# A change to a kernel

A Trainium2 kernel in Tile. Each change is traced through the code before it is run; then its result is given, and at the end why.

## The inputs

From the reference program:

~~~python
D_MODEL = 1024
BATCH = 1
SEQ = 2048
DEPTH = 1
HEAD_DIM = 64
SB_HEADS = 8
SB_WIDTH = SB_HEADS * HEAD_DIM
DIFF_HEADS = 4
DIFF_QK_WIDTH = DIFF_HEADS * 2 * HEAD_DIM
DIFF_V_DIM = 2 * HEAD_DIM
DIFF_WIDTH = DIFF_HEADS * DIFF_V_DIM
BLOCK_Q = 128
NORM_EPS = 1e-6
SPLIT_SIZES = (SB_WIDTH, SB_WIDTH, SB_WIDTH, SB_WIDTH,
               DIFF_QK_WIDTH, DIFF_QK_WIDTH, DIFF_WIDTH, DIFF_WIDTH,
               D_MODEL, D_MODEL)
IN_COLS = sum(SPLIT_SIZES)
kernel_name = "stickbreak_diffattn_gated_hybrid"
_drawn_inputs = setup_inputs
def setup_inputs(seed: int = 0) -> dict:
    key = jax.random.key(seed)
    ks = jax.random.split(key, 14)
    f32 = jnp.float32
    nrm = lambda k, shape, s: jax.random.normal(k, shape, f32) * s
    return {
        "x": nrm(ks[0], (BATCH, SEQ, D_MODEL), 1.0),
        "pre_norm_g": 1.0 + nrm(ks[1], (DEPTH, D_MODEL), 0.02),
        "w_in": nrm(ks[2], (DEPTH, D_MODEL, IN_COLS), D_MODEL ** -0.5),
        "b_gate": nrm(ks[3], (DEPTH, 2 * D_MODEL), 0.02),
        "lambda_q1": nrm(ks[4], (DEPTH, HEAD_DIM), 0.1),
        "lambda_k1": nrm(ks[5], (DEPTH, HEAD_DIM), 0.1),
        "lambda_q2": nrm(ks[6], (DEPTH, HEAD_DIM), 0.1),
        "lambda_k2": nrm(ks[7], (DEPTH, HEAD_DIM), 0.1),
        "subln_g": 1.0 + nrm(ks[8], (DEPTH, DIFF_V_DIM), 0.02),
        "w_o_sb": nrm(ks[9], (DEPTH, SB_WIDTH, D_MODEL), SB_WIDTH ** -0.5),
        "w_o_diff": nrm(ks[10], (DEPTH, DIFF_WIDTH, D_MODEL), DIFF_WIDTH ** -0.5),
        "w_out": nrm(ks[11], (DEPTH, D_MODEL, D_MODEL), D_MODEL ** -0.5),
        "post_norm_g": 1.0 + nrm(ks[12], (DEPTH, D_MODEL), 0.02),
    }
def setup_inputs(seed=0):
    import zlib
    import numpy as np
    out = dict(_drawn_inputs(seed))
    spreads = {}
    factors = {'b_gate': 8.0,
     'lambda_k1': 3.14,
     'lambda_q2': 3.304,
     'subln_g': 4.951,
     'post_norm_g': 4.086}
    for name, (base, spread) in spreads.items():
        noise = np.random.default_rng([zlib.crc32(name.encode()), seed]).standard_normal(out[name].shape)
        drawn = base * np.exp(spread * noise) if base else spread * noise
        out[name] = __import__('jax').numpy.asarray(drawn.astype(out[name].dtype))
    for name, factor in factors.items():
        out[name] = (out[name] * factor).astype(out[name].dtype)
    return out
~~~

## The kernel

This version passes the check below.

~~~python
from contextlib import ExitStack
import concourse.bass as bass
import concourse.tile as tile
from concourse import mybir
from concourse.masks import make_identity
from concourse._compat import with_exitstack
F32 = mybir.dt.float32
F32R = mybir.dt.float32r
BF16 = mybir.dt.bfloat16
I32 = mybir.dt.int32
AF = mybir.ActivationFunctionType
ALU = mybir.AluOpType
AX = mybir.AxisListType
PSUM = bass.MemoryType.PSUM
DRAM = bass.MemoryType.DRAM
P = 128
S = 2048
DM = 1024
NC = DM // P
HALF = 1024
CH = 512
CQ = 256
NPAIR = 4
NDIFF = 4
EPS = 1e-6
LATER = 50
LATER_AV = 200
LEAD = 1
SIDES = ((2, 2, 2, 2, 2, 2, 2, 6), (2, 2, 2, 2, 2, 2, 2, 6))
SCALE = 0.125
LAMBDA_INIT = 0.2
SLOPES = [2.0 ** (-8.0 * (h + 1) / NDIFF) for h in range(NDIFF)]
BIG = 1e30
OFF = dict(sb_q=0, sb_k=512, sb_v=1024, sb_z=1536, df_q=2048, df_k=2560, df_v=3072, df_z=3584, g=4096)
def key_chunks(L):
    out, c = [], 0
    while L - c > 0:
        rest = L - c
        w = min(CH, rest)
        if CH < rest < CH + 256:
            w = rest - 256
        out.append((c, w))
        c += w
    return out
@with_exitstack
def hybrid_layer(ctx: ExitStack, tc: tile.TileContext, x, pre_g, w_in, b_gate, lq1, lk1, lq2, lk2, subln_g, w_o_sb, w_o_df, w_out, post_g, out):
    nc = tc.nc
    x2, out2, w2 = x[0], out[0], w_in[0]
    const = ctx.enter_context(tc.tile_pool(name="const", bufs=1))
    dram = ctx.enter_context(tc.tile_pool(name="dram", bufs=1, space=DRAM))
    hpool = ctx.enter_context(tc.tile_pool(name="hpool", bufs=2))
    small = ctx.enter_context(tc.tile_pool(name="small", bufs=4))
    psS = ctx.enter_context(tc.tile_pool(name="psS", bufs=3, space=PSUM))
    psT = ctx.enter_context(tc.tile_pool(name="psT", bufs=2, space=PSUM))
    psO = ctx.enter_context(tc.tile_pool(name="psO", bufs=1, space=PSUM))
    psP = ctx.enter_context(tc.tile_pool(name="psP", bufs=2, space=PSUM))
    ident = const.tile([P, P], F32, name="ident")
    make_identity(nc, ident)
    identb = const.tile([P, P], BF16, name="identb")
    nc.vector.tensor_copy(identb, ident)
    maskb = const.tile([P, P], BF16, name="maskb")
    nc.gpsimd.memset(maskb, 0.0)
    nc.gpsimd.affine_select(maskb, maskb, pattern=[[-1, P]], compare_op=ALU.is_gt, fill=-BIG, base=0, channel_multiplier=1)
    tc.cur_priority += 1000
    gpre = const.tile([P, NC], F32, name="gpre")
    bg = const.tile([P, 16], F32, name="bg")
    sg08 = const.tile([P, 1], F32, name="sg08")
    with nc.allow_non_contiguous_dma(reason="small vectors"):
        with tc.high_priority():
            nc.sync.dma_start(gpre, pre_g[0].rearrange("(c p) -> p c", p=P))
        nc.sync.dma_start(bg, b_gate[0].rearrange("(c p) -> p c", p=P))
        nc.sync.dma_start(sg08, subln_g[0].rearrange("(p o) -> p o", o=1))
    nc.vector.tensor_scalar_mul(sg08, sg08, 1.0 - LAMBDA_INIT)
    lv = const.tile([P, 4, 64], F32, name="lv")
    for i, a in enumerate((lq1, lk1, lq2, lk2)):
        nc.sync.dma_start(lv[:, i, :], a.to_broadcast((P, 64)))
    ls = const.tile([P, 8], F32, name="ls")
    lscr = const.tile([P, 64], F32, name="lscr")
    for i in range(2):
        nc.vector.tensor_tensor_reduce(lscr, lv[:, 2 * i, :], lv[:, 2 * i + 1, :], scale=1.0, scalar=0.0, op0=ALU.mult, op1=ALU.add, accum_out=ls[:, i:i + 1])
    nc.scalar.activation(ls[:, 2:4], ls[:, 0:2], AF.Sigmoid)
    nc.scalar.activation(ls[:, 4:6], ls[:, 0:2], AF.Sigmoid, scale=-1.0)
    nc.vector.reciprocal(ls[:, 4:6], ls[:, 4:6])
    nc.vector.tensor_mul(ls[:, 2:4], ls[:, 2:4], ls[:, 4:6])
    neglam = const.tile([P, 1], F32, name="neglam")
    nc.vector.tensor_sub(neglam, ls[:, 3:4], ls[:, 2:3])
    nc.vector.tensor_scalar_add(neglam, neglam, -LAMBDA_INIT)
    tc.cur_priority -= 1000
    k_dram = [dram.tile([P, HALF], F32R, name=f"k_dram{i}") for i in range(16)]
    v_dram = [dram.tile([P, 8, P], F32R, name=f"v_dram{i}") for i in range(8)]
    vd_dram = [dram.tile([P, 8, 2 * P], F32R, name=f"vd_dram{i}") for i in range(NDIFF)]
    zb_dram = [dram.tile([P, S], F32, name=f"zb_dram{i}") for i in range(NPAIR)]
    z_dram = [dram.tile([P, S], F32, name=f"z_dram{i}") for i in range(NDIFF)]
    g_dram = [dram.tile([P, S], F32, name=f"g_dram{i}") for i in range(16)]
    uh_dram = [dram.tile([P, S], F32R, name=f"uh_dram{i}") for i in range(8)]
    ul_dram = [dram.tile([P, S], F32R, name=f"ul_dram{i}") for i in range(8)]
    vcarry = const.tile([P, NPAIR], F32, name="vcarry")
    nc.vector.memset(vcarry, 0.0)
    def rsqrt(v, n, name):
        y = small.tile([P, 8], I32, name=f"{name}_y", tag="rs_y")[:, :n]
        t = small.tile([P, 8], F32, name=f"{name}_t", tag="rs_t")[:, :n]
        nc.vector.tensor_scalar(y, v.bitcast(I32), 1, None, ALU.logical_shift_right)
        nc.vector.tensor_scalar(y, y, -1.0, 1597463007.0, ALU.mult, ALU.add)
        yf = y.bitcast(F32)
        for _ in range(3):
            nc.vector.tensor_mul(t, yf, yf)
            nc.vector.scalar_tensor_tensor(t, t, -0.5, v, ALU.mult, ALU.mult)
            nc.vector.scalar_tensor_tensor(yf, t, 1.5, yf, ALU.add, ALU.mult)
        return yf
    class lane:
        def __init__(self, off):
            self.off = off
        def __enter__(self):
            tc.cur_priority = tc.cur_priority + self.off
        def __exit__(self, *e):
            tc.cur_priority = tc.cur_priority - self.off
    def copy(dst, src):
        nc.sync.dma_start(dst.bitcast(F32), src.bitcast(F32))
    def split_w(src, hi, lo, raw):
        nc.sync.dma_start(raw, src)
        nc.gpsimd.tensor_scalar(hi, raw, 1.0, 0.0, ALU.mult, ALU.add)
        nc.vector.tensor_sub(lo, raw, hi.bitcast(F32))
    early_w = {}
    def load_w(col, name):
        if col in early_w:
            return early_w.pop(col)
        hi = wpool.tile([P, 8, P], F32R, name=f"{name}_hi", tag="w_hi")
        lo = wpool.tile([P, 8, P], F32R, name=f"{name}_lo", tag="w_lo")
        src = w2[:, col:col + P].rearrange("(c p) n -> p c n", p=P)
        for k in range(2):
            cs = slice(4 * k, 4 * k + 4)
            split_w(src[:, cs, :], hi[:, cs, :], lo[:, cs, :], wpool.tile([P, 4, P], F32, name=f"{name}_raw{k}", tag="raw"))
        return hi, lo
    def mm3(ps, w, r, cs):
        n, last = 0, 3 * len(cs) - 1
        for c in cs:
            for a, b in ((w[0], r[0]), (w[0], r[1]), (w[1], r[0])):
                nc.tensor.matmul(ps, a[:, c, :], b[:, c, :], start=n == 0, stop=n == last)
                n += 1
    BUFS = {"K": 3, "V": 3, "Q": 8, "row": 4, "Th": 2, "Tl": 2, "vt": 1, "dv": 1, "zs": 3, "u": 2, "o": 1}
    apool = None
    def T(shape, dt, name, tag):
        return apool.tile(shape, dt, name=name, tag=tag, bufs=BUFS[tag])
    hT = {}
    def load_x(hf, gl, tags):
        t0 = hf * HALF + gl * CH
        ss = small.tile([P, 8], F32, name=f"xss_{hf}_{gl}", tag="xss")
        xs = []
        sqs = [T([P, CH], F32, f"xsq_{hf}_{gl}_{m}", ("vt", "dv")[m]) for m in range(2)]
        for r2 in range(2):
            xt = T([P, 2, DM], F32, f"x_{hf}_{gl}_{r2}", tags[r2])
            for k in range(2):
                r = 2 * r2 + k
                nc.sync.dma_start(xt[:, k, :], x2[t0 + r * P:t0 + (r + 1) * P, :])
                for m in range(2):
                    nc.scalar.activation(sqs[m], xt[:, k, m * CH:(m + 1) * CH], AF.Square, accum_out=ss[:, 4 * m + r:4 * m + r + 1])
                xs.append(xt[:, k, :])
        v = small.tile([P, 4], F32, name=f"xv_{hf}_{gl}", tag="xv")
        nc.vector.tensor_add(v, ss[:, 0:4], ss[:, 4:8])
        nc.vector.tensor_scalar(v, v, 1.0 / DM, EPS, ALU.mult, ALU.add)
        rstd = rsqrt(v, 4, f"xr_{hf}_{gl}")
        for r in range(4):
            nc.vector.tensor_scalar_mul(xs[r], xs[r], rstd[:, r:r + 1])
        return xs
    def build_h(hf, gl, xs):
        hh = hpool.tile([P, NC, CH], F32R, name=f"hh_{hf}_{gl}", tag="hh")
        hl = hpool.tile([P, NC, CH], F32R, name=f"hl_{hf}_{gl}", tag="hl")
        for c in range(NC):
            pool, tag = ((psP, "pj"), (psS, "S"))[c % 2]
            ps = pool.tile([P, CH], F32, name=f"hps_{hf}_{gl}_{c}", tag=tag)
            with lane(LATER):
                for r in range(4):
                    nc.tensor.transpose(ps[:, r * P:(r + 1) * P], xs[r][:, c * P:(c + 1) * P], ident)
            nc.scalar.activation(hh[:, c, :], ps, AF.Copy, scale=gpre[:, c:c + 1])
            nc.vector.scalar_tensor_tensor(hl[:, c, :], ps, gpre[:, c:c + 1], hh[:, c, :].bitcast(F32), ALU.mult, ALU.subtract)
        hT[hf, gl] = (hh, hl)
    def proj_ps(w, hf, gl, name):
        ps = psP.tile([P, CH], F32, name=name, tag="pj")
        with lane(LATER):
            mm3(ps, w, hT[hf, gl], range(NC))
        return ps
    def proj_k(st, col, hf, idx, name):
        w = load_w(col, f"{name}_w")
        ka = T([P, S], F32R, f"{name}_a", "K")
        kb = T([P, S], F32R, f"{name}_b", "K")
        st["K"] = ka, kb
        if hf:
            copy(ka[:, :HALF], k_dram[idx])
            copy(kb[:, :HALF], k_dram[idx + 1])
        for gl in range(2):
            ps = proj_ps(w, hf, gl, f"{name}_ps{gl}")
            cs = slice(hf * HALF + gl * CH, hf * HALF + (gl + 1) * CH)
            nc.scalar.activation(ka[0:64, cs], ps[0:64], AF.Copy)
            nc.vector.tensor_sub(ka[64:128, cs], ps[0:64], ka[0:64, cs].bitcast(F32))
            nc.scalar.activation(kb[64:128, cs], ps[64:128], AF.Copy)
            nc.vector.tensor_sub(kb[0:64, cs], ps[64:128], kb[64:128, cs].bitcast(F32))
            yield
        if not hf:
            copy(k_dram[idx], ka[:, :HALF])
            copy(k_dram[idx + 1], kb[:, :HALF])
    def proj_q(st, col, hf, scale, name):
        w = load_w(col, f"{name}_w")
        q = st["Q"] = [[None, None], [None, None]]
        for gl in range(2):
            ps = proj_ps(w, hf, gl, f"{name}_ps{gl}")
            q1s = [T([P, CH], F32R, f"{name}_1_{gl}_{hd}", "Q") for hd in range(2)]
            q2 = T([P, CH], F32R, f"{name}_2_{gl}", "Q")
            for hd in range(2):
                own, other = (slice(0, 64), slice(64, 128)) if hd == 0 else (slice(64, 128), slice(0, 64))
                q1 = q1s[hd]
                nc.scalar.activation(q1[own], ps[own], AF.Copy, scale=scale)
                if scale == 1.0:
                    nc.vector.tensor_sub(q2[own], ps[own], q1[own].bitcast(F32))
                else:
                    nc.vector.scalar_tensor_tensor(q2[own], ps[own], scale, q1[own].bitcast(F32), ALU.mult, ALU.subtract)
                copy(q1[other], q1[own])
                q[hd][gl] = (q1, q2[own])
            yield
    def proj_z(hf, gl, w, name):
        ps = proj_ps(w, hf, gl, name)
        sg = T([P, CH], F32, f"{name}_sg", "dv")
        nc.scalar.activation(sg, ps, AF.Sigmoid)
        zs = T([P, CH], F32, f"{name}_zs", "zs")
        nc.vector.tensor_mul(zs, ps, sg)
        return zs
    def side(hf):
        def z(d):
            w = load_w(OFF["df_z"] + d * P, f"zd{hf}{d}_w")
            for gl in range(2):
                t0 = hf * HALF + gl * CH
                zs = proj_z(hf, gl, w, f"zd{hf}{d}{gl}")
                nc.sync.dma_start(z_dram[d][:, t0:t0 + CH], zs)
                yield
        def g(k):
            w = load_w(OFF["g"] + k * P, f"g{hf}{k}_w")
            for gl in range(2):
                t0 = hf * HALF + gl * CH
                ps = proj_ps(w, hf, gl, f"g{hf}{k}{gl}")
                zs = T([P, CH], F32, f"g{hf}{k}{gl}_s", "zs")
                nc.scalar.activation(zs, ps, AF.Identity, bias=bg[:, k:k + 1])
                nc.sync.dma_start(g_dram[k][:, t0:t0 + CH], zs)
                yield
        return [z(d) for d in range(NDIFF)] + [g(k) for k in range(16)]
    def sb_project(p, hf):
        n = f"s{hf}{p}"
        st = {}
        def v():
            w = load_w(OFF["sb_v"] + p * P, f"{n}v_w")
            V = st["V"] = [T([P, 16, P], F32R, f"{n}v_{hd}", "V") for hd in range(2)]
            if hf:
                for hd in range(2):
                    copy(V[hd][:, 0:8, :], v_dram[2 * p + hd])
            for gl in range(2):
                ps = proj_ps(w, hf, gl, f"{n}v_ps{gl}")
                vt = T([P, CH], F32, f"{n}vt{gl}", "vt")
                nc.scalar.activation(vt, ps, AF.Copy)
                dv = T([P, CH], F32, f"{n}dv{gl}", "dv")
                nc.vector.tensor_sub(dv[:, 0:1], vcarry[:, p:p + 1], vt[:, 0:1])
                nc.vector.tensor_sub(dv[:, 1:], vt[:, 0:CH - 1], vt[:, 1:])
                nc.vector.tensor_copy(vcarry[:, p:p + 1], vt[:, CH - 1:])
                pt = psP.tile([P, 4, P], F32, name=f"{n}vps{gl}", tag="pj")
                with lane(LATER):
                    for b in range(4):
                        nc.tensor.transpose(pt[:, b, :], dv[:, b * P:(b + 1) * P], ident)
                b0 = hf * 8 + gl * 4
                for hd in range(2):
                    hi, lo = (slice(0, 64), slice(64, 128)) if hd == 0 else (slice(64, 128), slice(0, 64))
                    src = pt[:, :, hd * 64:(hd + 1) * 64]
                    nc.scalar.activation(V[hd][:, b0:b0 + 4, hi], src, AF.Copy)
                    nc.vector.tensor_sub(V[hd][:, b0:b0 + 4, lo], src, V[hd][:, b0:b0 + 4, hi].bitcast(F32))
                yield
            if not hf:
                for hd in range(2):
                    copy(v_dram[2 * p + hd], V[hd][:, 0:8, :])
        def z():
            w = load_w(OFF["sb_z"] + p * P, f"{n}z_w")
            for gl in range(2):
                t0 = hf * HALF + gl * CH
                zs = proj_z(hf, gl, w, f"{n}z{gl}")
                nc.sync.dma_start(zb_dram[p][:, t0:t0 + CH], zs)
                yield
        return [proj_q(st, OFF["sb_q"] + p * P, hf, 1.0, f"{n}q"), proj_k(st, OFF["sb_k"] + p * P, hf, 2 * p, f"{n}k"), v(), z()], st
    def store_u(u, idx, t0, name):
        uh = T([P, CH], F32R, f"{name}_uh", "Th")
        ul = T([P, CH], F32R, f"{name}_ul", "Tl")
        nc.scalar.activation(uh, u, AF.Copy)
        nc.vector.tensor_sub(ul, u, uh.bitcast(F32))
        copy(uh_dram[idx][:, t0:t0 + CH], uh)
        copy(ul_dram[idx][:, t0:t0 + CH], ul)
    def load_z(z, t0, name):
        zt = T([P, CH], F32, name, "zs")
        nc.sync.dma_start(zt, z[:, t0:t0 + CH])
        return zt
    def qk(ps, K, q, qs, c0, ww, hd, last=True):
        own = slice(64 * hd, 64 * hd + 64)
        nc.tensor.matmul(ps[:, :ww], q[0][:, qs], K[:, c0:c0 + ww], start=True, stop=False)
        nc.tensor.matmul(ps[:, :ww], q[1][:, qs], K[own, c0:c0 + ww], start=False, stop=last)
    def sb_group(p, hf, hd, gl, K, V, q, u):
        n = f"a{hf}{p}{hd}{gl}"
        G = 2 * hf + gl
        O = psO.tile([P, CH], F32, name=f"{n}_O", tag="O")
        prev = None
        for kc in range(G, -1, -1):
            R = T([P, 4, CH], F32, f"{n}_R{kc}", "row")
            for r in range(4):
                w = P * (r + 1) if kc == G else CH
                ww = max(w, 256)
                qs = slice(r * P, (r + 1) * P)
                ps = psS.tile([P, CH], F32, name=f"{n}_S{kc}{r}", tag="S")
                qk(ps, K, q, qs, kc * CH, ww, hd, kc != G)
                if kc == G:
                    nc.tensor.matmul(ps[:, qs], identb, maskb, start=False, stop=True)
                if r % 2 == 0:
                    bg_ = T([P, 4, CH], F32, f"{n}_b{kc}{r}", "row")
                b, g = bg_[:, 2 * (r % 2), :w], bg_[:, 2 * (r % 2) + 1, :w]
                nc.scalar.activation(b, ps[:, :w], AF.Sigmoid, scale=SCALE)
                nc.scalar.activation(g, ps[:, :w], AF.Sigmoid, scale=-SCALE)
                init = 0.0 if kc == G else prev[:, r, 0:1]
                nc.vector.tensor_tensor_scan(R[:, r, :w][:, ::-1], g[:, ::-1], b[:, ::-1], init, ALU.mult, ALU.subtract)
            prev = R
            for j in range(4):
                r0 = j if kc == G else 0
                pt = psT.tile([P, CH], F32, name=f"{n}_T{kc}{j}", tag="T")
                for r in range(r0, 4):
                    nc.tensor.transpose(pt[:, r * P:(r + 1) * P], R[:, r, j * P:(j + 1) * P], ident)
                hi = T([P, CH], F32R, f"{n}_h{kc}{j}", "Th")
                lo = T([P, CH], F32R, f"{n}_l{kc}{j}", "Tl")
                c0, m0 = r0 * P, min(r0 * P, 256)
                if m0 < c0:
                    nc.gpsimd.memset(hi[:, m0:c0].bitcast(F32), 0.0)
                    nc.gpsimd.memset(lo[:, m0:c0].bitcast(F32), 0.0)
                nc.scalar.activation(hi[:, c0:], pt[:, c0:], AF.Copy)
                nc.vector.tensor_sub(lo[:, c0:], pt[:, c0:], hi[:, c0:].bitcast(F32))
                lhs = V[:, kc * 4 + j, :]
                with lane(LATER_AV):
                    nc.tensor.matmul(O[:, m0:], lhs, hi[:, m0:], start=kc == G and j == 0, stop=False)
                    nc.tensor.matmul(O[:, m0:], lhs, lo[:, m0:], start=False, stop=kc == 0 and j == 3)
            yield 0.7 if kc == G else 1
        own, other = (slice(0, 64), slice(64, 128)) if hd == 0 else (slice(64, 128), slice(0, 64))
        nc.scalar.activation(u[own], O[other], AF.Copy)
        nc.vector.tensor_add(u[own], O[own], u[own])
    def sb_attend(p, hf, st):
        us = [T([P, CH], F32, f"u{hf}{p}{gl}", "u") for gl in range(2)]
        for hd in range(2):
            for gl in range(2):
                yield from sb_group(p, hf, hd, gl, st["K"][hd], st["V"][hd], st["Q"][hd][gl], us[gl])
        for gl in range(2):
            t0 = hf * HALF + gl * CH
            zt = load_z(zb_dram[p], t0, f"uz{hf}{p}{gl}")
            nc.vector.tensor_mul(us[gl], us[gl], zt)
            store_u(us[gl], p, t0, f"us{hf}{p}{gl}")
    def df_project(d, hf):
        n = f"d{hf}{d}"
        st = {}
        def v():
            w = load_w(OFF["df_v"] + d * P, f"{n}v_w")
            V = st["V"] = [None, None]
            if hf:
                V[0] = T([P, 8, 2 * P], F32R, f"{n}V0", "V")
                copy(V[0], vd_dram[d])
            V[hf] = T([P, 8, 2 * P], F32R, f"{n}V1", "V")
            for gl in range(2):
                ps = proj_ps(w, hf, gl, f"{n}v_ps{gl}")
                vt = T([P, CH], F32, f"{n}vt{gl}", "vt")
                nc.scalar.activation(vt, ps, AF.Copy)
                pt = psP.tile([P, 4, P], F32, name=f"{n}vps{gl}", tag="pj")
                with lane(LATER):
                    for b in range(4):
                        nc.tensor.transpose(pt[:, b, :], vt[:, b * P:(b + 1) * P], ident)
                bs = slice(gl * 4, gl * 4 + 4)
                nc.scalar.activation(V[hf][:, bs, 0:P], pt, AF.Copy)
                nc.vector.tensor_sub(V[hf][:, bs, P:2 * P], pt, V[hf][:, bs, 0:P].bitcast(F32))
                yield
            if not hf:
                copy(vd_dram[d], V[0])
        return [proj_q(st, OFF["df_q"] + d * P, hf, SCALE, f"{n}q"), proj_k(st, OFF["df_k"] + d * P, hf, 8 + 2 * d, f"{n}k"), v()], st
    def df_block(d, hf, ii, st, bm, o, ss, l1):
        n = f"f{hf}{d}"
        K, V, Q = st["K"], st["V"], st["Q"]
        i = 8 * hf + ii
        L = P * (i + 1)
        gl, qs = ii // 4, slice((ii % 4) * P, (ii % 4 + 1) * P)
        base = S - P - P * i
        rows = []
        l2 = small.tile([P, 1], F32, name=f"{n}_l2_{ii}", tag="dl2")
        for m in range(2):
            row = T([P, S], F32, f"{n}_row{m}_{ii}", "row")
            mx = small.tile([P, 8], F32, name=f"{n}_mx{m}_{ii}", tag="mx")
            ck = key_chunks(L)
            for ci, (c0, w) in enumerate(ck):
                ps = psS.tile([P, CH], F32, name=f"{n}_S{ii}{m}{ci}", tag="S")
                qk(ps, K[m], Q[m][gl], qs, c0, max(w, 256), m)
                nc.vector.tensor_tensor_reduce(row[:, c0:c0 + w], ps[:, :w], bm[:, base + c0:base + c0 + w], scale=1.0, scalar=-3e38, op0=ALU.add, op1=ALU.max, accum_out=mx[:, ci:ci + 1])
            nc.vector.tensor_reduce(mx[:, 7:8], mx[:, :len(ck)], axis=AX.X, op=ALU.max, negate=True)
            nc.scalar.activation(row[:, :L], row[:, :L], AF.Exp, bias=mx[:, 7:8], accum_out=l1[:, ii:ii + 1] if m == 0 else l2)
            rows.append(row)
        nc.vector.reciprocal(l2, l2)
        nc.vector.scalar_tensor_tensor(l2, l1[:, ii:ii + 1], l2, neglam, ALU.mult, ALU.mult)
        nc.vector.scalar_tensor_tensor(rows[0][:, :L], rows[1][:, :L], l2, rows[0][:, :L], ALU.mult, ALU.add)
        O = psO.tile([P, CH], F32, name=f"{n}_O{ii}", tag="O")
        for j0 in range(0, i + 1, 4):
            nb = min(4, i + 1 - j0)
            pt = psT.tile([P, CH], F32, name=f"{n}_T{ii}{j0}", tag="T")
            for b in range(nb):
                nc.tensor.transpose(pt[:, b * P:(b + 1) * P], rows[0][:, (j0 + b) * P:(j0 + b + 1) * P], ident)
            hi = T([P, CH], F32R, f"{n}_h{ii}{j0}", "Th")
            lo = T([P, CH], F32R, f"{n}_l{ii}{j0}", "Tl")
            nc.scalar.activation(hi[:, :nb * P], pt[:, :nb * P], AF.Copy)
            nc.vector.tensor_sub(lo[:, :nb * P], pt[:, :nb * P], hi[:, :nb * P].bitcast(F32))
            for b in range(nb):
                j = j0 + b
                rhs = V[j // 8][:, j % 8, :]
                nc.tensor.matmul(O[:, :2 * P], hi[:, b * P:(b + 1) * P], rhs, start=j == 0, stop=False)
                nc.tensor.matmul(O[:, :2 * P], lo[:, b * P:(b + 1) * P], rhs, start=False, stop=j == i)
        oo = o[:, ii % 4, :]
        nc.scalar.activation(oo, O[:, P:2 * P], AF.Copy)
        nc.vector.tensor_add(oo, O[:, 0:P], oo)
        sq = T([P, P], F32, f"{n}_sq{ii}", "vt")
        nc.vector.tensor_tensor_reduce(sq, oo, oo, scale=1.0, scalar=0.0, op0=ALU.mult, op1=ALU.add, accum_out=ss[:, ii:ii + 1])
    def df_attend(d, hf, st):
        n = f"f{hf}{d}"
        bm = T([P, S], F32, f"{n}_bm", "row")
        bi = bm.bitcast(I32)
        nc.gpsimd.iota(bi, pattern=[[1, S]], base=P - S, channel_multiplier=-1)
        nc.gpsimd.tensor_scalar(bm, bi, SLOPES[d], 0.0, ALU.mult, ALU.add)
        nc.gpsimd.affine_select(bm, bm, pattern=[[-1, S]], compare_op=ALU.is_ge, fill=-BIG, base=S - P, channel_multiplier=1)
        ss = small.tile([P, 8], F32, name=f"{n}_ss", tag="dss")
        l1 = small.tile([P, 8], F32, name=f"{n}_l1", tag="dl1")
        for gl in range(2):
            o = T([P, 4, P], F32, f"{n}_o{gl}", "o")
            for ii in range(4 * gl, 4 * gl + 4):
                df_block(d, hf, ii, st, bm, o, ss, l1)
                yield 8 * hf + ii + 1
            t0 = hf * HALF + gl * CH
            g4 = slice(4 * gl, 4 * gl + 4)
            v = small.tile([P, 4], F32, name=f"{n}_v{gl}", tag="dv_")
            nc.vector.tensor_mul(v, l1[:, g4], l1[:, g4])
            nc.vector.tensor_scalar_mul(v, v, EPS)
            nc.vector.scalar_tensor_tensor(v, ss[:, g4], 1.0 / P, v, ALU.mult, ALU.add)
            rstd = rsqrt(v, 4, f"{n}_r{gl}")
            pt = psT.tile([P, CH], F32, name=f"{n}_UT{gl}", tag="T")
            for b in range(4):
                nc.vector.tensor_scalar_mul(o[:, b, :], o[:, b, :], rstd[:, b:b + 1])
                nc.tensor.transpose(pt[:, b * P:(b + 1) * P], o[:, b, :], ident)
            u = T([P, CH], F32, f"{n}_u{gl}", "u")
            zt = load_z(z_dram[d], t0, f"{n}_z{gl}")
            nc.vector.scalar_tensor_tensor(u, pt, sg08, zt, ALU.mult, ALU.mult)
            store_u(u, 4 + d, t0, f"{n}us{gl}")
    def load_wo():
        tiles = []
        for m in range(2):
            lo = hpool.tile([P, NC, CH], F32R, name=f"wol{m}", tag="hl")
            hi = hpool.tile([P, NC, CH], F32R, name=f"woh{m}", tag="hh")
            cs = slice(m * CH, (m + 1) * CH)
            for c in range(NC):
                src = (w_o_sb, w_o_df)[c // 4][0][(c % 4) * P:(c % 4 + 1) * P, cs]
                split_w(src, hi[:, c, :], lo[:, c, :], T([P, CH], F32, f"wo_raw{m}{c}", "Q"))
            tiles.append((hi, lo))
        return tiles
    def load_wout():
        out_ = []
        for m in range(2):
            parts = [[], []]
            for k in range(2):
                tag = (("K", "V"), ("row", "row"))[m][k]
                lo = T([P, 4, CH], F32R, f"wtl{m}{k}", tag)
                hi = T([P, 4, CH], F32R, f"wth{m}{k}", tag)
                for c in range(4):
                    r = (4 * k + c) * P
                    split_w(w_out[0][r:r + P, m * CH:(m + 1) * CH], hi[:, c, :], lo[:, c, :], T([P, CH], F32, f"wt_raw{m}{k}{c}", "Q"))
                parts[0].append(hi)
                parts[1].append(lo)
            out_.append(parts)
        return out_
    def load_u(q):
        t0 = q * CQ
        uh = T([P, NC, CQ], F32R, f"uh{q}", "K")
        ul = T([P, NC, CQ], F32R, f"ul{q}", "V")
        for e in range(8):
            copy(uh[:, e, :], uh_dram[e][:, t0:t0 + CQ])
            copy(ul[:, e, :], ul_dram[e][:, t0:t0 + CQ])
        return uh, ul
    def merge(q, wo):
        U = load_u(q)
        t0 = q * CQ
        if q % 2:
            mh, ml = ([T([P, 2, CQ], F32R, f"m{q}{part}{k}", "Q") for k in range(4)] for part in range(2))
        else:
            mh, ml = ([wpool.tile([P, 4, CQ], F32R, name=f"m{q}{part}{k}", tag=("w_hi", "w_lo")[part]) for k in range(2)] for part in range(2))
        mh, ml = ([t[:, c, :] for t in ts_ for c in range(t.shape[1])] for ts_ in (mh, ml))
        for db in range(8):
            n = f"y{q}{db}"
            w = [t[:, :, (db % 4) * P:(db % 4 + 1) * P] for t in wo[db // 4]]
            ps = psP.tile([P, 2, CQ], F32, name=n, tag="pj")
            gt = T([P, 2, CQ], F32, f"{n}g", "zs")
            for br in range(2):
                nc.sync.dma_start(gt[:, br, :], g_dram[8 * br + db][:, t0:t0 + CQ])
                with lane(LATER):
                    mm3(ps[:, br, :], w, U, range(4 * br, 4 * br + 4))
            nc.scalar.activation(gt, gt, AF.Sigmoid)
            nc.vector.tensor_mul(gt, ps, gt)
            nc.gpsimd.tensor_add(gt[:, 0, :], gt[:, 0, :], gt[:, 1, :])
            nc.scalar.activation(mh[db], gt[:, 0, :], AF.Copy)
            nc.vector.tensor_sub(ml[db], gt[:, 0, :], mh[db].bitcast(F32))
        return mh, ml
    def finish(q, M, wt, pgb):
        t0 = q * CQ
        for tb in range(CQ // P):
            rs = slice(t0 + tb * P, t0 + (tb + 1) * P)
            ss = small.tile([P, 2], F32, name=f"oss{q}{tb}", tag="oss")
            xrs, ors = [], []
            for m in range(2):
                cs = slice(m * CH, (m + 1) * CH)
                xr = T([P, CH], F32, f"xr{q}{tb}{m}", "Th")
                nc.sync.dma_start(xr, x2[rs, cs])
                ps = psS.tile([P, CH], F32, name=f"o{q}{tb}{m}", tag="S")
                i = 0
                for c in range(NC):
                    for a, b in ((0, 0), (0, 1), (1, 0)):
                        nc.tensor.matmul(ps, M[a][c][:, tb * P:(tb + 1) * P], wt[m][b][c // 4][:, c % 4, :], start=i == 0, stop=i == 3 * NC - 1)
                        i += 1
                sq = T([P, CH], F32, f"osq{q}{tb}{m}", "vt")
                orow = T([P, CH], F32, f"or{q}{tb}{m}", "Tl")
                nc.scalar.activation(sq, ps, AF.Square, accum_out=ss[:, m:m + 1])
                nc.scalar.activation(orow, ps, AF.Copy)
                xrs.append(xr)
                ors.append(orow)
            v = small.tile([P, 1], F32, name=f"ov{q}{tb}", tag="ov")
            nc.vector.tensor_add(v, ss[:, 0:1], ss[:, 1:2])
            nc.vector.tensor_scalar(v, v, 1.0 / DM, EPS, ALU.mult, ALU.add)
            rstd = rsqrt(v, 1, f"orr{q}{tb}")
            for m in range(2):
                nc.vector.scalar_tensor_tensor(ors[m], ors[m], rstd, pgb[m], ALU.mult, ALU.mult)
                nc.gpsimd.tensor_add(xrs[m], xrs[m], ors[m])
                nc.sync.dma_start(out2[rs, m * CH:(m + 1) * CH], xrs[m])
    with tc.tile_pool(name="wpool", bufs=2, reuse_waits="tile") as wpool, tc.tile_pool(name="att", bufs=1, reuse_waits="tile") as apool:
        xs = [load_x(0, gl, ("V", "VK"[gl])) for gl in range(2)]
        for c in (OFF["sb_q"], OFF["sb_k"]):
            early_w[c] = load_w(c, f"first_w{c}")
        build_h(0, 0, xs[0])
        heads = [(hf, sb, i) for hf in range(2) for sb in (1, 0) for i in range(4)]
        project = lambda hf, sb, i: (sb_project if sb else df_project)(i, hf)
        def run(steps):
            for f in steps:
                for _ in f:
                    pass
        def by_chunk(a, b):
            for _ in range(2):
                for f in (a, b):
                    next(f)
                    yield
            for f in (a, b):
                next(f, None)
        steps, st = project(*heads[0])
        both = by_chunk(*steps[:2])
        next(both), next(both)
        build_h(0, 1, xs[1])
        run([both, *steps[2:]])
        sides = side(0)
        for k, (hf, sb, i) in enumerate(heads):
            nxt = heads[k + 1] if k + 1 < len(heads) else None
            turn = nxt and nxt[0] != hf
            fill = [sides.pop(0) for _ in range(SIDES[hf][k % 8])]
            after, st2 = [], None
            if nxt and not turn:
                steps, st2 = project(*nxt)
                fill += steps if sb else steps[:1]
                after = [] if sb else steps[1:]
            total = 8 * hf + 4.8 if sb else sum(range(8 * hf + 1, 8 * hf + 9))
            n_fill, done, at = 2 * len(fill), 0, 0.0
            if turn or not nxt:
                fill[-2:] = [by_chunk(*fill[-2:])]
            if turn:
                x0 = load_x(1, 0, "VV")
            def stream():
                for f in fill:
                    yield from f
            fs = stream()
            for w in (sb_attend if sb else df_attend)(i, hf, st):
                at += w
                while done < n_fill and done < LEAD + n_fill * at / total:
                    done += 1
                    next(fs, None)
            for _ in fs:
                pass
            run(after)
            if turn:
                assert not sides
                build_h(1, 0, x0)
                steps, st2 = project(*nxt)
                both = by_chunk(*steps[:2])
                next(both), next(both)
                build_h(1, 1, load_x(1, 1, "KV"))
                run([both, *steps[2:]])
                sides = side(1)
            st = st2
        assert not sides
        wo = load_wo()
        M = merge(0, wo)
        wt = load_wout()
        pgb = [T([P, CH], F32, f"pgb{m}", "u") for m in range(2)]
        for m in range(2):
            nc.sync.dma_start(pgb[m], post_g[:, m * CH:(m + 1) * CH].to_broadcast((P, CH)))
        for q in range(S // CQ):
            M2 = merge(q + 1, wo) if q + 1 < S // CQ else None
            finish(q, M, wt, pgb)
            M = M2
_INS = ["x", "pre_norm_g", "w_in", "b_gate", "lambda_q1", "lambda_k1", "lambda_q2", "lambda_k2", "subln_g", "w_o_sb", "w_o_diff", "w_out", "post_norm_g"]
_OUTS = [((1, 2048, 1024), "float32")]
def kernel(**inputs):
    import numpy as _np
    import concourse.bacc as _bacc
    import concourse.tile as _tile
    from concourse import mybir as _mybir
    from concourse.bass_utils import run_bass_kernel_spmd as _run
    nc = _bacc.Bacc("TRN2", target_bir_lowering=False, num_devices=1)
    arrays, args = {}, []
    for name in _INS:
        a = _np.ascontiguousarray(inputs[name])
        arrays[f"in_{name}_dram"] = a
        args.append(nc.dram_tensor(f"in_{name}_dram", a.shape, _mybir.dt.from_np(a.dtype), kind="ExternalInput").ap())
    for i, (shape, dtype) in enumerate(_OUTS):
        dt = _mybir.dt.from_np(_np.dtype(dtype))
        args.append(nc.dram_tensor(f"out_{i}_dram", shape, dt, kind="ExternalOutput").ap())
    with _tile.TileContext(nc, schedule_with_timeline_sim=True) as tc:
        hybrid_layer(tc, *args)
    r = _run(nc, [arrays], core_ids=[0])
    got = tuple(r.results[0][f"out_{i}_dram"] for i in range(len(_OUTS)))
    return got[0]
~~~

## The check

Each version is built for the chip and then run in the instruction-level simulator with its race detector on. The run must end, and the outputs must be finite and agree with the reference within bounds. A version can fail by a data race, a semaphore race, a deadlock, NaN or inf, wrong values, a read of memory that it has not written, or a refusal by the build. The simulator fills memory that was never written with NaN and refuses most reads of bytes that still belong to an earlier tile. Tile gives a tile its slot at its first write; tiles of one tag take their slots in the order in which the code first writes them, while other ready work may be reordered; a deadlock over slots is found when the kernel is built. The race detector takes semaphore waits and drains, with what follows from them, as order. Queue order serves between TensorE's matmuls and transposes, except in the row-tile case below; on another engine it does not order a compute instruction's write after an earlier compute instruction's read, whatever the distance. It also counts as data races, when nothing orders them, two engines on one PSUM bank and 32-partition quadrant, reads included; two matmuls from different row tiles of one tiling mode into one bank and quadrant; and two Pool instructions in which different Q7 cores both read or both write the same 16 partitions, the cores being counted from each operand's start partition. A wait on an engine's compute instruction covers its earlier compute instructions. Most reads of SBUF or PSUM bytes last written under another tensor's name are refused, padding included.

## Change 1, to the kernel above

~~~diff
--- before.py
+++ after.py
@@ -7,6 +7,7 @@
 F32 = mybir.dt.float32
 F32R = mybir.dt.float32r
 BF16 = mybir.dt.bfloat16
+F16 = mybir.dt.float16
 I32 = mybir.dt.int32
 AF = mybir.ActivationFunctionType
 ALU = mybir.AluOpType
@@ -61,6 +62,8 @@
     maskb = const.tile([P, P], BF16, name="maskb")
     nc.gpsimd.memset(maskb, 0.0)
     nc.gpsimd.affine_select(maskb, maskb, pattern=[[-1, P]], compare_op=ALU.is_gt, fill=-BIG, base=0, channel_multiplier=1)
+    ones = const.tile([P, 1], F32, name="ones")
+    nc.vector.memset(ones, 1.0)
     tc.cur_priority += 1000
     gpre = const.tile([P, NC], F32, name="gpre")
     bg = const.tile([P, 16], F32, name="bg")
@@ -137,7 +140,7 @@
             for a, b in ((w[0], r[0]), (w[0], r[1]), (w[1], r[0])):
                 nc.tensor.matmul(ps, a[:, c, :], b[:, c, :], start=n == 0, stop=n == last)
                 n += 1
-    BUFS = {"K": 3, "V": 3, "Q": 8, "row": 4, "Th": 2, "Tl": 2, "vt": 1, "dv": 1, "zs": 3, "u": 2, "o": 1}
+    BUFS = {"K": 3, "V": 3, "Q": 7, "row": 4, "Th": 2, "Tl": 2, "vt": 1, "dv": 1, "zs": 2, "u": 2, "bm": 1, "bd": 1}
     apool = None
     def T(shape, dt, name, tag):
         return apool.tile(shape, dt, name=name, tag=tag, bufs=BUFS[tag])
@@ -295,6 +298,9 @@
         own = slice(64 * hd, 64 * hd + 64)
         nc.tensor.matmul(ps[:, :ww], q[0][:, qs], K[:, c0:c0 + ww], start=True, stop=False)
         nc.tensor.matmul(ps[:, :ww], q[1][:, qs], K[own, c0:c0 + ww], start=False, stop=last)
+    def qk_part(part, ps, K, q, qs, c0, ww, hd, last):
+        own = slice(64 * hd, 64 * hd + 64) if part else slice(0, P)
+        nc.tensor.matmul(ps[:, :ww], q[part][:, qs], K[own, c0:c0 + ww], start=part == 0, stop=last)
     def sb_group(p, hf, hd, gl, K, V, q, u):
         n = f"a{hf}{p}{hd}{gl}"
         G = 2 * hf + gl
@@ -374,77 +380,107 @@
             if not hf:
                 copy(vd_dram[d], V[0])
         return [proj_q(st, OFF["df_q"] + d * P, hf, SCALE, f"{n}q"), proj_k(st, OFF["df_k"] + d * P, hf, 8 + 2 * d, f"{n}k"), v()], st
-    def df_block(d, hf, ii, st, bm, o, ss, l1):
+    def df_row(d, hf, ii, st, bias, l1):
         n = f"f{hf}{d}"
-        K, V, Q = st["K"], st["V"], st["Q"]
+        K, Q = st["K"], st["Q"]
+        bm, bd = bias
         i = 8 * hf + ii
         L = P * (i + 1)
         gl, qs = ii // 4, slice((ii % 4) * P, (ii % 4 + 1) * P)
-        base = S - P - P * i
-        rows = []
         l2 = small.tile([P, 1], F32, name=f"{n}_l2_{ii}", tag="dl2")
+        rows = [T([P, S], F32, f"{n}_row{m}_{ii}", "row") for m in range(2)]
+        mxs = [small.tile([P, 8], F32, name=f"{n}_mx{m}_{ii}", tag="mx") for m in range(2)]
+        ck = key_chunks(L)
+        for ci, (c0, w) in enumerate(ck):
+            pss = [psS.tile([P, CH], F32, name=f"{n}_S{ii}{m}{ci}", tag="S") for m in range(2)]
+            for part in range(2):
+                for m in range(2):
+                    qk_part(part, pss[m], K[m], Q[m][gl], qs, c0, max(w, 256), m, part == 1)
+            for m in range(2):
+                b0 = S - P - P * i + c0
+                own = P if ci == len(ck) - 1 else 0
+                pieces = [(0, w - own, bm[:, b0:b0 + w - own], ci)] if w > own else []
+                if own:
+                    pieces.append((w - P, P, bd, 6))
+                for p0, pw, bias_, col in pieces:
+                    nc.vector.tensor_tensor_reduce(rows[m][:, c0 + p0:c0 + p0 + pw], pss[m][:, p0:p0 + pw], bias_, scale=1.0, scalar=-3e38, op0=ALU.add, op1=ALU.max, accum_out=mxs[m][:, col:col + 1])
+        n_mx = len(ck) - (ck[-1][1] == P)
         for m in range(2):
-            row = T([P, S], F32, f"{n}_row{m}_{ii}", "row")
-            mx = small.tile([P, 8], F32, name=f"{n}_mx{m}_{ii}", tag="mx")
-            ck = key_chunks(L)
-            for ci, (c0, w) in enumerate(ck):
-                ps = psS.tile([P, CH], F32, name=f"{n}_S{ii}{m}{ci}", tag="S")
-                qk(ps, K[m], Q[m][gl], qs, c0, max(w, 256), m)
-                nc.vector.tensor_tensor_reduce(row[:, c0:c0 + w], ps[:, :w], bm[:, base + c0:base + c0 + w], scale=1.0, scalar=-3e38, op0=ALU.add, op1=ALU.max, accum_out=mx[:, ci:ci + 1])
-            nc.vector.tensor_reduce(mx[:, 7:8], mx[:, :len(ck)], axis=AX.X, op=ALU.max, negate=True)
-            nc.scalar.activation(row[:, :L], row[:, :L], AF.Exp, bias=mx[:, 7:8], accum_out=l1[:, ii:ii + 1] if m == 0 else l2)
-            rows.append(row)
+            mx = mxs[m]
+            if n_mx:
+                nc.vector.tensor_reduce(mx[:, 5:6], mx[:, :n_mx], axis=AX.X, op=ALU.max)
+                nc.vector.tensor_scalar(mx[:, 7:8], mx[:, 5:6], mx[:, 6:7], -1.0, ALU.max, ALU.mult)
+            else:
+                nc.vector.tensor_scalar(mx[:, 7:8], mx[:, 6:7], -1.0, None, ALU.mult)
+            nc.scalar.activation(rows[m][:, :L], rows[m][:, :L], AF.Exp, bias=mx[:, 7:8], accum_out=l1[:, ii:ii + 1] if m == 0 else l2)
         nc.vector.reciprocal(l2, l2)
         nc.vector.scalar_tensor_tensor(l2, l1[:, ii:ii + 1], l2, neglam, ALU.mult, ALU.mult)
         nc.vector.scalar_tensor_tensor(rows[0][:, :L], rows[1][:, :L], l2, rows[0][:, :L], ALU.mult, ALU.add)
-        O = psO.tile([P, CH], F32, name=f"{n}_O{ii}", tag="O")
-        for j0 in range(0, i + 1, 4):
-            nb = min(4, i + 1 - j0)
+        return rows[0]
+    def df_pair(d, hf, ii, st, rows, O):
+        n = f"f{hf}{d}"
+        V = st["V"]
+        i = 8 * hf + ii
+        for j0 in range(0, i, 2):
             pt = psT.tile([P, CH], F32, name=f"{n}_T{ii}{j0}", tag="T")
-            for b in range(nb):
-                nc.tensor.transpose(pt[:, b * P:(b + 1) * P], rows[0][:, (j0 + b) * P:(j0 + b + 1) * P], ident)
+            edge = j0 + 1 == i
+            for jj in range(2):
+                for b in range(2):
+                    if not (edge and jj == 1 and b == 0):
+                        nc.tensor.transpose(pt[:, (2 * jj + b) * P:(2 * jj + b + 1) * P], rows[b][:, (j0 + jj) * P:(j0 + jj + 1) * P], ident)
             hi = T([P, CH], F32R, f"{n}_h{ii}{j0}", "Th")
             lo = T([P, CH], F32R, f"{n}_l{ii}{j0}", "Tl")
-            nc.scalar.activation(hi[:, :nb * P], pt[:, :nb * P], AF.Copy)
-            nc.vector.tensor_sub(lo[:, :nb * P], pt[:, :nb * P], hi[:, :nb * P].bitcast(F32))
-            for b in range(nb):
-                j = j0 + b
-                rhs = V[j // 8][:, j % 8, :]
-                nc.tensor.matmul(O[:, :2 * P], hi[:, b * P:(b + 1) * P], rhs, start=j == 0, stop=False)
-                nc.tensor.matmul(O[:, :2 * P], lo[:, b * P:(b + 1) * P], rhs, start=False, stop=j == i)
-        oo = o[:, ii % 4, :]
-        nc.scalar.activation(oo, O[:, P:2 * P], AF.Copy)
-        nc.vector.tensor_add(oo, O[:, 0:P], oo)
-        sq = T([P, P], F32, f"{n}_sq{ii}", "vt")
-        nc.vector.tensor_tensor_reduce(sq, oo, oo, scale=1.0, scalar=0.0, op0=ALU.mult, op1=ALU.add, accum_out=ss[:, ii:ii + 1])
+            if edge:
+                nc.gpsimd.memset(hi[:, 2 * P:3 * P].bitcast(F32), 0.0)
+                nc.gpsimd.memset(lo[:, 2 * P:3 * P].bitcast(F32), 0.0)
+            for cs in (slice(0, 2 * P), slice(3 * P, 4 * P)) if edge else (slice(0, CH),):
+                nc.scalar.activation(hi[:, cs], pt[:, cs], AF.Copy)
+                nc.vector.tensor_sub(lo[:, cs], pt[:, cs], hi[:, cs].bitcast(F32))
+            for jj in range(2):
+                j = j0 + jj
+                vh, vl = (V[j // 8][:, j % 8, e * P:(e + 1) * P] for e in range(2))
+                ms = slice(2 * jj * P, 2 * (jj + 1) * P)
+                for e, (a, r) in enumerate(((vh, hi), (vh, lo), (vl, hi))):
+                    nc.tensor.matmul(O, a, r[:, ms], start=j == 0 and e == 0, stop=j == i and e == 2)
     def df_attend(d, hf, st):
         n = f"f{hf}{d}"
-        bm = T([P, S], F32, f"{n}_bm", "row")
-        bi = bm.bitcast(I32)
-        nc.gpsimd.iota(bi, pattern=[[1, S]], base=P - S, channel_multiplier=-1)
-        nc.gpsimd.tensor_scalar(bm, bi, SLOPES[d], 0.0, ALU.mult, ALU.add)
-        nc.gpsimd.affine_select(bm, bm, pattern=[[-1, S]], compare_op=ALU.is_ge, fill=-BIG, base=S - P, channel_multiplier=1)
-        ss = small.tile([P, 8], F32, name=f"{n}_ss", tag="dss")
+        bm = T([P, S], F16, f"{n}_bm", "bm")
+        bd = T([P, P], F32, f"{n}_bd", "bd")
+        bi = T([P, S], F32, f"{n}_bi", "row")
+        nc.gpsimd.iota(bi.bitcast(I32), pattern=[[1, S]], base=P - S, channel_multiplier=-1)
+        nc.gpsimd.tensor_scalar(bm, bi.bitcast(I32), SLOPES[d], 0.0, ALU.mult, ALU.add)
+        nc.gpsimd.tensor_scalar(bd, bi[:, S - P:].bitcast(I32), SLOPES[d], 0.0, ALU.mult, ALU.add)
+        nc.gpsimd.affine_select(bd, bd, pattern=[[-1, P]], compare_op=ALU.is_ge, fill=-BIG, base=0, channel_multiplier=1)
         l1 = small.tile([P, 8], F32, name=f"{n}_l1", tag="dl1")
         for gl in range(2):
-            o = T([P, 4, P], F32, f"{n}_o{gl}", "o")
+            t0 = hf * HALF + gl * CH
+            O = psO.tile([P, CH], F32, name=f"{n}_O{gl}", tag="O")
+            rows = []
             for ii in range(4 * gl, 4 * gl + 4):
-                df_block(d, hf, ii, st, bm, o, ss, l1)
+                rows.append(df_row(d, hf, ii, st, (bm, bd), l1))
+                if ii % 2:
+                    df_pair(d, hf, ii, st, rows, O[:, (ii % 4 - 1) * P:(ii % 4 + 1) * P])
+                    rows = []
                 yield 8 * hf + ii + 1
-            t0 = hf * HALF + gl * CH
-            g4 = slice(4 * gl, 4 * gl + 4)
+            zt = load_z(z_dram[d], t0, f"{n}_z{gl}")
+            sq = T([P, CH], F32, f"{n}_sq{gl}", "vt")
+            u = T([P, CH], F32, f"{n}_u{gl}", "u")
+            nc.scalar.activation(sq, O, AF.Square)
+            nc.vector.scalar_tensor_tensor(u, O, sg08, zt, ALU.mult, ALU.mult)
+            pq = psT.tile([P, CH], F32, name=f"{n}_UQ{gl}", tag="T")
+            for b in range(4):
+                nc.tensor.matmul(pq[:, b:b + 1], sq[:, b * P:(b + 1) * P], ones, start=True, stop=True)
             v = small.tile([P, 4], F32, name=f"{n}_v{gl}", tag="dv_")
-            nc.vector.tensor_mul(v, l1[:, g4], l1[:, g4])
+            nc.vector.tensor_mul(v, l1[:, 4 * gl:4 * gl + 4], l1[:, 4 * gl:4 * gl + 4])
             nc.vector.tensor_scalar_mul(v, v, EPS)
-            nc.vector.scalar_tensor_tensor(v, ss[:, g4], 1.0 / P, v, ALU.mult, ALU.add)
+            nc.vector.scalar_tensor_tensor(v, pq[:, 0:4], 1.0 / P, v, ALU.mult, ALU.add)
             rstd = rsqrt(v, 4, f"{n}_r{gl}")
+            rb = T([P, 4, P], F32, f"{n}_rb{gl}", "dv")
+            nc.vector.tensor_copy(rb, rstd.unsqueeze(2).to_broadcast([P, 4, P]))
             pt = psT.tile([P, CH], F32, name=f"{n}_UT{gl}", tag="T")
             for b in range(4):
-                nc.vector.tensor_scalar_mul(o[:, b, :], o[:, b, :], rstd[:, b:b + 1])
-                nc.tensor.transpose(pt[:, b * P:(b + 1) * P], o[:, b, :], ident)
-            u = T([P, CH], F32, f"{n}_u{gl}", "u")
-            zt = load_z(z_dram[d], t0, f"{n}_z{gl}")
-            nc.vector.scalar_tensor_tensor(u, pt, sg08, zt, ALU.mult, ALU.mult)
+                nc.tensor.transpose(pt[:, b * P:(b + 1) * P], rb[:, b, :], ident)
+            nc.vector.tensor_mul(u, u, pt)
             store_u(u, 4 + d, t0, f"{n}us{gl}")
     def load_wo():
         tiles = []
~~~

### Trace

1. The diff, hunk by hunk.
 - `F16` is added as a name.
 - `ones` is a new `const` tile [P,1] F32, set by `nc.vector.memset`.
 - `BUFS`: `Q` 8→7, `zs` 3→2, `o` removed, `bm` 1 and `bd` 1 added.
 - `qk_part` is new: one matmul of the q/K pair, chosen by `part`.
 - `df_block` becomes `df_row` (scores, maxima, exp, combine; tags `S`, `row`, small `mx`, `dl2`) and `df_pair` (transposes in `T`, `Th`/`Tl`, transposed product into a 256-column piece of `O`).
 - `df_attend`: `bm` in F16, `bd` in F32, `bi` in a `row` slot. `O` is one bank per `gl`. The tail uses `vt`, `u`, `dv`, `zs` and two `T` tiles.
 - `load_wo`, `load_wout`, `merge` and `finish` are not touched.

2. SBUF space, per partition. Removed: one `Q` (2048 B), one `zs` (2048 B), `o` (2048 B), and the small `dss` tag. Added: `bm` 2048×2 = 4096 B, `bd` 512 B, and `ones` 4 B before padding. The net is about 1.5 KB less, so space is no issue.

3. The bias. `bm` holds slope × (k + P − S − p). Slopes are 2^-2, 2^-4, 2^-6 and 2^-8, and the integer factor is at most 2047 in magnitude over the columns read, which fits in 11 significant bits, so F16 is exact there.
 Does any row read `bm` on its diagonal block, where no mask was applied? The last chunk gives `own = P`, and its last 128 columns use the masked `bd`. For i=0, `ck=[(0,128)]`, `w > own` is false, and only `bd` is used. Both bias tiles are written on Pool before these reads, and their inputs go through `bi`.

4. The maxima. For L=128, n_mx = 1−1 = 0, and the `else` branch reads only column 6. For L=512 (one chunk of 512), columns 0 and 6 are written and n_mx=1. For L=640, `key_chunks` gives 384 then 256, so columns 0, 1 and 6 are written and n_mx=2. For L=2048 there are four chunks, columns 0..3 and 6. Every column that is read was written.

5. Score banks. `pss` takes two `S` tiles out of three. `part` 0 starts each bank and `part` 1 stops it, with the two groups in separate banks, so neither `start` clears the other's bits. Operands with `own` of 64 rows match between q[1] and K, because `q2[own]` has the same partitions.

6. `row` slots. `bi` uses one slot and is finished after `bd`. The first row of a pair takes two and leaves one live; the second takes two more, so three are live out of four.

7. `df_pair`, hf=0, ii=1: i=1, j0=0, edge true. The transposes fill pt columns 0:128, 128:256 and 384:512. Columns 256:384 of `hi`/`lo` are zeroed by Pool, and the copies skip them. All 512 columns are then defined before the matmuls. For ii=7: j0=0,2,4 full, j0=6 edge. Row `b=0` (i=6) has keys to 896, and its blocks 0..6 are read while block 7 is skipped.

8. The `O` bank. Pair one's group in columns 0:256 ends with `stop` before pair two's `start`. The second `start` clears `has_written` bits for the whole 2 KiB bank × quadrants but not data, as the Trainium skill's PSUM page states, and pair one accumulates no more after that. The tail reads `O` after both. Sum of squares: `sq` is [feature, query], and `ones` contracts the partitions, giving query on partitions in `pq[:, b]`. `rb` transposed puts rstd along the free axis, matching `u`. These hold together.

9. `zs` with two slots: every user fills one tile, stores it or consumes it, and holds at most one at a time. `merge` holds `gt` within one `db`. Two slots suffice.

10. `Q` with seven slots, during attention. `proj_q` creates three tiles per `gl`, six per head. The current head holds six, so one is free for the next head. In the df loop for hf=0, `proj_q` gl0 is emitted after ii=5, when the current gl0's three slots are already released. Its gl1 part is emitted after ii=6 and waits for the current gl1's tiles, which are freed by ii=7's score matmuls. Those need `S`, `row` and K, none of which the waiting projection holds. In sb, slots come back after each group, and groups take no `pj`, `vt` or `zs`. That part makes progress.

11. `Q` elsewhere: `load_wo` and `load_wout` use one short raw tile at a time. `merge` for odd q reads:
 `mh, ml = ([T([P, 2, CQ], F32R, f"m{q}{part}{k}", "Q") for k in range(4)] for part in range(2))`.
 That is 4 tiles × 2 parts = 8 tiles, each [P,2,256] F32R = 2048 B. Eight was exactly the old count of slots. Does anything free one before the eighth is written?

12. For q=1, first writes run with db: db=0 writes `mh[0]` (slot 1) and `ml[0]` (slot 2); db=2 takes slots 3 and 4; db=4 takes 5 and 6; db=6 writes `mh[6]` into slot 7. Then `ml[6]`, by `nc.vector.tensor_sub(ml[db], gt[:, 0, :], mh[db].bitcast(F32))`, needs an eighth slot. All raw `Q` tiles written earlier can be finished, but their slots are among the same seven.

13. What would release one of the seven? Their readers are the matmuls of `finish(1, ...)`, `M[a][c][:, tb * P:(tb + 1) * P]`, for tb=0,1 and m=0,1, so each tile is read in four accumulation groups. Each group also runs c to 7 and uses `M[1][6]` and `M[1][7]`, which are in the eighth tile.
 Could the scheduler run early-c matmuls of all four groups first and so free `mh[0]`? Each group has its own `ps` from tag `S`, which has `bufs=3`. The fourth group (tb=1, m=1) gets a bank only once an earlier one is evacuated, and evacuation by `AF.Square` and `AF.Copy` needs that group's c=6,7 products, hence the eighth tile. So no reading order frees a slot.

14. The cycle is: `ml[6]` of q=1 waits for a `Q` slot; the slot waits for the fourth group of `finish(1)`; that waits for an `S` bank; the bank waits for a group that reads `ml[6]`. Even q uses `wpool` (`w_hi`, `w_lo`, two each) and is not affected, so the first blocked call is `merge(1, wo)`, which the q=0 loop trip issues.

15. Ranking. The arithmetic and PSUM use of the rewritten attention trace cleanly. The slot cycle is fixed by tile counts, holds on every schedule, and is met at build time before any value is computed. The forecast is a deadlock over the `Q` slots, found when the kernel is built.

Verdict before the run: it deadlocks (chance of passing: 3 in 100).

### Result

The version deadlocked.

~~~text
DeadlockException: Deadlock detected!
Tile y20g_19760 (needed by I-19761, InstDMACopy from kernel.py::533) is waiting for a slot of tag 'zs' of pool 'att' (bufs=2); all of that tag's slots are held by y16g_19502, y17g_19535.
Tile m113_19302 (needed by I-19533, InstTensorTensor from kernel.py::540) is waiting for a slot of tag 'Q' of pool 'att' (bufs=7); all of that tag's slots are held by m100_19295, m101_19296, m102_19297, m103_19298, m110_19299, m111_19300, m112_19301.
Tile uh3_20193 (needed by I-20195, InstDMACopy from kernel.py::121) is waiting for a slot of tag 'K' of pool 'att' (bufs=3); all of that tag's slots are held by uh2_19737, wth00_19202, wtl00_19201.
Tile ul3_20194 (needed by I-20196, InstDMACopy from kernel.py::121) is waiting for a slot of tag 'V' of pool 'att' (bufs=3); all of that tag's slots are held by ul2_19738, wth01_19220, wtl01_19219.
Tile y22_19825 (needed by I-19828, InstMatmult from kernel.py::141) is waiting for a slot of tag 'pj' of pool 'psP' (bufs=2); all of that tag's slots are held by y20_19759, y21_19792.
Tile xr110_20109 (needed by I-20110, InstDMACopy from kernel.py::551) is waiting for a slot of tag 'Th' of pool 'att' (bufs=2); all of that tag's slots are held by xr100_20024, xr101_20055.
Tile o111_20142 (needed by I-20143, InstMatmult from kernel.py::556) is waiting for a slot of tag 'S' of pool 'psS' (bufs=3); all of that tag's slots are held by o100_20026, o101_20057, o110_20111.
If the tiles on a line above must be live at the same time, raise bufs= for their tag or give some of them another tag.
  line 661, in kernel: with _tile.TileContext(nc, schedule_with_timeline_sim=True) as tc:
~~~

## Trying a fix

Steps 11 to 14 found it: `m113` is the eighth tile of `merge(1, wo)`, and `m100` to `m112` hold all seven `Q` slots that the change left. An eighth slot is needed; `dv` has one of equal size, idle in the tail, so SBUF need not grow.

~~~diff
--- before.py
+++ after.py
@@ -521,5 +521,5 @@
         t0 = q * CQ
         if q % 2:
-            mh, ml = ([T([P, 2, CQ], F32R, f"m{q}{part}{k}", "Q") for k in range(4)] for part in range(2))
+            mh, ml = ([T([P, 2, CQ], F32R, f"m{q}{part}{k}", "dv" if part and k == 3 else "Q") for k in range(4)] for part in range(2))
         else:
             mh, ml = ([wpool.tile([P, 4, CQ], F32R, name=f"m{q}{part}{k}", tag=("w_hi", "w_lo")[part]) for k in range(2)] for part in range(2))
~~~

Seven tiles take the seven `Q` slots and the eighth takes `dv`, whose last earlier user is `rb` of the final `df_attend`. Later odd merges wait only for a `finish` already issued, as with eight slots before. Both tiles are 2048 B, so no space is added. The other waits listed follow from `m113`. The remaining risk is a value or race fault in the rewritten attention, which the deadlock kept from running. Chance of passing: 87 in 100.

The patched version passed the check.

The run confirms that placing the eighth tile on `dv` removes the cycle, and that the rewritten attention passes with `Q` at 7; the patched version was not run on a chip. The patch cures the fault and gives up no part of the change. The other place shown is `"Q": 7` in `BUFS`; raising it to 8 would take back that entry of the change and add 2048 B, which no run tried.

## Why change 1 failed

The rule that decides the case is slots per tag against tiles that must be live together: the last tile needs its slot before any of the earlier ones can have its last read. It comes from the code and the message. In the passing kernel the eighth `Q` slot protected the unchanged line in `merge`.

On a chip. The build stops while the instructions are being ordered, so no program exists and nothing reaches a chip.

The trace in hindsight. Steps 11 to 14 decided it, and they hold. Step 13 names only the matmuls of `finish` as readers; the `mh` tiles are also read by `nc.vector.tensor_sub` in `merge`, which does not alter the cycle. The patched version, which keeps `Q` at 7 and `zs` at 2 and changes just one tile of the odd-q merge, passed. That settles in the simulator the doubts closed in steps 3 to 10 about the F16 bias, the maxima columns, the `O` bank and the slots during attention. Step 10 worked out the df emission order for hf=0 alone; hf=1 was not traced there.

To carry over. When a change lowers a tag's `bufs`, count the tiles live at once in every user of that tag, also in functions the diff does not touch, here the eight odd-q tiles of `merge`. Then ask whether all the readers of at least one of them can finish before the last of them is written.
